# A change to a kernel

A Trainium2 kernel in Tile. Each change is traced through the code before it is run; then its result is given, and at the end why.

## The inputs

From the reference program:

~~~python
D_MODEL = 2048
BATCH = 1
SEQ = 512
DEPTH = 1
HEAD_DIM = 64
MIX_WIDTH = D_MODEL
SWA_WIDTH = 3 * MIX_WIDTH // 8
SWA_HEADS = SWA_WIDTH // HEAD_DIM
SWA_KV_HEADS = SWA_HEADS // 3
SWA_GROUP = SWA_HEADS // SWA_KV_HEADS
WINDOW = 128
SWA_BLOCK = 128
REL_BUCKETS = 32
REL_MAX_DIST = 128
GLA_WIDTH = 3 * MIX_WIDTH // 8
GLA_HEADS = 4
GLA_DV = GLA_WIDTH // GLA_HEADS
GLA_DK = GLA_DV // 2
GLA_LOWRANK = 16
GLA_CHUNK = 64
GATE_NORMALIZER = 16.0
GATE_LOG_MIN = -1.0
SB_WIDTH = MIX_WIDTH - SWA_WIDTH - GLA_WIDTH
SB_HEADS = SB_WIDTH // HEAD_DIM
SB_BLOCK = 128
D_FF = 4 * D_MODEL
RMS_EPS = 1e-6
NEG_INF = -1e30
PROJ_SIZES = (
    SWA_WIDTH, SWA_KV_HEADS * HEAD_DIM, SWA_KV_HEADS * HEAD_DIM,
    GLA_HEADS * GLA_DK, GLA_HEADS * GLA_DK, GLA_WIDTH, GLA_WIDTH, GLA_LOWRANK,
    SB_WIDTH, SB_WIDTH, SB_WIDTH,
)
PROJ_WIDTH = sum(PROJ_SIZES)
kernel_name = 'hybrid_swa_gla_stickbreak_block'
_drawn_inputs = setup_inputs
def setup_inputs(seed: int = 0) -> dict:
    key = jax.random.key(seed)
    ks = jax.random.split(key, 15)
    f32 = jnp.float32
    def nrm(k, shape, scale):
        return jax.random.normal(k, shape, f32) * scale
    def gain(k, shape):
        return 1.0 + 0.05 * jax.random.normal(k, shape, f32)
    return {
        'x': nrm(ks[0], (BATCH, SEQ, D_MODEL), 1.0),
        'norm_mix': gain(ks[1], (DEPTH, D_MODEL)),
        'w_in': nrm(ks[2], (DEPTH, D_MODEL, PROJ_WIDTH), D_MODEL ** -0.5),
        'swa_sinks': nrm(ks[3], (DEPTH, SWA_HEADS), 0.5),
        'rel_bias': nrm(ks[4], (REL_BUCKETS, SWA_HEADS), 0.5),
        'gla_gate_w': nrm(ks[5], (DEPTH, GLA_LOWRANK, GLA_HEADS * GLA_DK), GLA_LOWRANK ** -0.5),
        'gla_gate_b': nrm(ks[6], (DEPTH, GLA_HEADS * GLA_DK), 0.1),
        'gla_norm': gain(ks[7], (DEPTH, GLA_DV)),
        'swa_out_norm': gain(ks[8], (DEPTH, SWA_WIDTH)),
        'sb_out_norm': gain(ks[9], (DEPTH, SB_WIDTH)),
        'w_out': nrm(ks[10], (DEPTH, MIX_WIDTH, D_MODEL), MIX_WIDTH ** -0.5),
        'norm_mlp': gain(ks[11], (DEPTH, D_MODEL)),
        'w_mlp_in': nrm(ks[12], (DEPTH, D_MODEL, D_FF), D_MODEL ** -0.5),
        'w_mlp_out': nrm(ks[13], (DEPTH, D_FF, D_MODEL), D_FF ** -0.5),
        'norm_final': gain(ks[14], (D_MODEL,)),
    }
def setup_inputs(seed=0):
    import zlib
    import numpy as np
    out = dict(_drawn_inputs(seed))
    spreads = {}
    factors = {'swa_sinks': 5.782,
     'gla_gate_b': 4.081,
     'gla_norm': 10.212,
     'sb_out_norm': 7.697,
     'swa_out_norm': 4.263,
     'norm_mlp': 2.99}
    for name, (base, spread) in spreads.items():
        noise = np.random.default_rng([zlib.crc32(name.encode()), seed]).standard_normal(out[name].shape)
        drawn = base * np.exp(spread * noise) if base else spread * noise
        out[name] = __import__('jax').numpy.asarray(drawn.astype(out[name].dtype))
    for name, factor in factors.items():
        out[name] = (out[name] * factor).astype(out[name].dtype)
    return out
~~~

## The kernel

This version passes the check below.

~~~python
import math
from contextlib import ExitStack, nullcontext
import numpy as np
import concourse.bass as bass
import concourse.tile as tile
from concourse import mybir
from concourse._compat import with_exitstack
F32 = mybir.dt.float32
F32R = mybir.dt.float32r
BF16 = mybir.dt.bfloat16
I32 = mybir.dt.int32
AF = mybir.ActivationFunctionType
ALU = mybir.AluOpType
AX = mybir.AxisListType
P = 128
SEQ = 512
NT = SEQ // P
DM = 2048
DFF = 8192
HD = 64
SWA_H = 12
SWA_KV = 4
GLA_H = 4
DK = 96
DV = 192
LR = 16
SB_H = 8
EPS = 1e-6
NEG = -1e30
O_AQ, O_AK, O_AV = 0, 768, 1024
O_BQ, O_BK, O_BV, O_BR, O_LR = 1280, 1664, 2048, 2816, 3584
O_CQ, O_CK, O_CV = 3600, 4112, 4624
def host_constants():
    f = np.float32
    c = np.zeros((P, 4 * P + 2), f)
    i = np.arange(P)
    same = (i[:, None] // 64) == (i[None, :] // 64)
    c[:, 0:P] = np.eye(P, dtype=f)
    c[:, P : 2 * P] = ((i[:, None] <= i[None, :]) & same).astype(f)
    c[:, 2 * P : 3 * P] = ((i[:, None] > i[None, :]) & same).astype(f)
    c[:, 3 * P] = i < 64
    c[:, 3 * P + 1] = i >= 64
    c[:, 3 * P + 2 :] = np.where(i[None, :] >= i[:, None], f(NEG), f(0))
    dist = 255 - np.arange(384)
    inside = (dist >= 0) & (dist < 128)
    d = np.clip(dist, 0, 127)
    ratio = np.log(np.maximum(d, 1).astype(f) / f(16)) / f(math.log(128 / 16))
    large = np.minimum(16 + (ratio * f(16)).astype(np.int32), 31)
    bucket = np.where(d < 16, d, large)
    oh = np.zeros((33, 384), f)
    oh[bucket[inside], np.nonzero(inside)[0]] = 1
    oh[32] = np.where(inside, f(0), f(NEG))
    return c, oh
@with_exitstack
def trunk(ctx, tc, x, norm_mix, w_in, sinks, rel_bias, gate_w, gate_b, gla_norm,
          swa_norm, sb_norm, w_out, norm_mlp, w1, w2, norm_final, hconst, honehot, out):
    nc = tc.nc
    V, S, G, T = nc.vector, nc.scalar, nc.gpsimd, nc.tensor
    S.preload_act_table_set("natural_log_exp_and_others")
    cst = ctx.enter_context(tc.tile_pool(name="cst", bufs=1))
    wp = ctx.enter_context(tc.tile_pool(name="wp", bufs=2))
    tp4 = ctx.enter_context(tc.tile_pool(name="tp4", bufs=4))
    sm = ctx.enter_context(tc.tile_pool(name="sm", bufs=4))
    dp = ctx.enter_context(tc.tile_pool(name="dp", bufs=1, space=bass.MemoryType.DRAM))
    pg = ctx.enter_context(tc.tile_pool(name="pg", bufs=4, space=bass.MemoryType.PSUM))
    pz = ctx.enter_context(tc.tile_pool(name="pz", bufs=4, space=bass.MemoryType.PSUM))
    def bcast(src, n, parts=P):
        return src.rearrange("(o n) -> o n", o=1).broadcast_to([parts, n])
    ident = cst.tile([P, P], F32, name="ident")
    nc.sync.dma_start(ident, hconst[:, 0:P])
    mhalf = cst.tile([P, 4], F32, name="mhalf")
    V.memset(mhalf, -0.5)
    def rsqrt_mean(ss, n, width):
        v = sm.tile([P, n], F32, tag=f"v{n}", name="v")
        V.tensor_scalar(out=v, in0=ss, scalar1=1.0 / width, scalar2=EPS, op0=ALU.mult, op1=ALU.add)
        r = sm.tile([P, n], F32, tag=f"r{n}", name="r")
        G.tensor_tensor(out=r, in0=v, in1=mhalf[:, :n], op=ALU.pow)
        return r
    def split_psum(ps_ap, hi_ap, lo_ap):
        S.activation(hi_ap, ps_ap, AF.Copy)
        V.tensor_tensor(out=lo_ap, in0=ps_ap, in1=hi_ap.bitcast(F32), op=ALU.subtract)
    BANKS = {"z": 2, "o": 2}
    USE = {"tp": "o", "rps": "o", "bps": "o", "z": "z", "wtp": "o", "oC": "o", "lps": "o", "gate": "z", "bcum": "z",
           "blater": "z", "gtp": "o", "sp": "o", "dsp": "z", "oB": "o", "ptp": "o", "oA": "o"}
    def pbank(name):
        tag = USE[name]
        return pz.tile([P, 512], F32, tag=tag, name=name, bufs=BANKS[tag])
    def weights(segs, first=True):
        parts = []
        with tc.high_priority() if first else nullcontext():
            raw = wp.tile([P, 4, 512], F32, tag="raw", name="raw", bufs=2)
            c = 0
            for ap in segs:
                w = ap.shape[1]
                nc.sync.dma_start(raw[:, :, c : c + w], ap.rearrange("(k p) n -> p k n", p=P))
                c += w
            for half in range(2):
                part = raw[:, 2 * half : 2 * half + 2]
                hi = wp.tile([P, 2, 512], F32R, tag="whi", name="whi", bufs=3)
                lo = wp.tile([P, 2, 512], F32R, tag="wlo", name="wlo", bufs=3)
                S.activation(hi, part, AF.Copy)
                V.tensor_tensor(out=lo, in0=part, in1=hi.bitcast(F32), op=ALU.subtract)
                parts.append((hi, lo))
        return parts
    def products(ps, stat, mov, first, last):
        (sh, sl), (mh, ml) = stat, mov
        T.matmul(ps, lhsT=sh, rhs=mh, start=first, stop=False)
        T.matmul(ps, lhsT=sh, rhs=ml, start=False, stop=False)
        T.matmul(ps, lhsT=sl, rhs=mh, start=False, stop=last)
    def gemm_block(groups, acts, orient, evac, ahead=None):
        banks = []
        ng = len(groups)
        for gi, segs in enumerate(groups):
            wt = ahead(gi) if ahead else weights(segs)
            ah, al = acts[gi]
            for j in range(4):
                if gi == 0:
                    banks.append(pg.tile([P, 512], F32, tag="acc", name="acc"))
                js = slice(j * P, (j + 1) * P)
                for k in range(4):
                    wh, wl = wt[k // 2]
                    kk = k % 2
                    first = gi == 0 and k == 0
                    last = gi == ng - 1 and k == 3
                    if orient == "A":
                        products(banks[j], (ah[:, k, js], al[:, k, js]), (wh[:, kk], wl[:, kk]), first, last)
                    else:
                        products(banks[j], (wh[:, kk, js], wl[:, kk, js]), (ah[:, k], al[:, k]), first, last)
                if gi == ng - 1:
                    evac(j, banks[j])
    ph1 = ExitStack()
    hp = ph1.enter_context(tc.tile_pool(name="hp", bufs=4, side="right"))
    p0 = ph1.enter_context(tc.tile_pool(name="p0", bufs=1))
    ps = ph1.enter_context(tc.tile_pool(name="ps", bufs=1))
    p1 = ph1.enter_context(tc.tile_pool(name="p1", bufs=1))
    def new_h(name):
        return (hp.tile([P, 4, 512], F32R, tag="hh", name=name + "h"),
                hp.tile([P, 4, 512], F32R, tag="hl", name=name + "l"))
    def t4k(name, shape):
        return tp4.tile(list(shape), F32, tag="t", name=name)
    def sa(name, shape=(P, 512), dt=F32):
        return ps.tile(list(shape), dt, tag="sa", name=name, bufs=6)
    def sb(name, shape=(P, 384), dt=F32):
        return p0.tile(list(shape), dt, tag="sb", name=name, bufs=6)
    def own(tag, bufs, name, shape=(P, 512), dt=F32):
        pool = ps if tag in ("raw2", "qkh", "v", "bias") else p0 if tag == "bqk" else p1
        return pool.tile(list(shape), dt, tag=tag, name=name, bufs=bufs)
    def raw2(name):
        return own("raw2", 3, name)
    def qkh(name, shape=(P, 512), dt=F32):
        return own("qkh", 6, name, shape, dt)
    def stage(name):
        return own("stage", 3, name)
    def values(name):
        return own("v", 2, name, (P, NT, HD))
    def junk():
        return tp4.tile([P, 512], BF16, tag="junk", name="junk", bufs=2)
    def kgroups(cols):
        return [[w_in[g * 512 : (g + 1) * 512, a:b] for a, b in cols] for g in range(4)]
    gT = cst.tile([P, 16], F32, name="gT")
    nc.sync.dma_start(gT, norm_mix)
    hT = [new_h(f"hT{q}") for q in range(4)]
    ssq = sm.tile([P, NT, 4], F32, tag="ssq", name="ssq")
    cv_groups = kgroups([(O_CV, O_CV + 512)])
    cv_weights = {}
    for q in range(4):
        xs = []
        for t in range(NT):
            xt = [raw2] * 3 + [qkh] * 6 + [stage] * 3 + [sa] * 4
            xt = xt[4 * q + t]("xt")
            nc.sync.dma_start(xt, x[t * P : (t + 1) * P, q * 512 : (q + 1) * 512])
            xs.append(xt)
        if q < 2:
            cv_weights[q] = weights(cv_groups[q], False)
        for a in range(4):
            tp = pbank("tp")
            for t in range(NT):
                T.transpose(out=tp[:, t * P : (t + 1) * P], in_=xs[t][:, a * P : (a + 1) * P], identity=ident)
            g = gT[:, 4 * q + a : 4 * q + a + 1]
            S.activation(hT[q][0][:, a], tp, AF.Copy, scale=g)
            V.scalar_tensor_tensor(out=hT[q][1][:, a], in0=tp, scalar=g, in1=hT[q][0][:, a].bitcast(F32),
                                   op0=ALU.mult, op1=ALU.subtract)
        for t in range(NT):
            S.activation(junk(), xs[t], AF.Square, accum_out=ssq[:, t, q : q + 1])
    ss4 = sm.tile([P, NT], F32, tag="ss4", name="ss4")
    V.reduce_sum(ss4, ssq, axis=AX.X)
    rt = cst.tile([P, NT], F32, name="rt")
    V.tensor_copy(rt, rsqrt_mean(ss4, NT, DM))
    R = p1.tile([P, SEQ], F32, name="R")
    ones = p1.tile([P, P], F32, name="ones")
    V.memset(ones, 1.0)
    def spread_rows():
        rp_ = pbank("rps")
        for t in range(NT):
            diag = sb("diag", (P, P))
            V.tensor_scalar_mul(diag, ident, rt[:, t : t + 1])
            T.matmul(rp_[:, t * P : (t + 1) * P], lhsT=ones, rhs=diag, start=True, stop=True)
        V.tensor_copy(R, rp_)
    dmix = {k: dp.tile([SEQ, w], F32, name=f"dmix{k}") for k, w in ((1536, 512), (0, 512), (512, 256), (768, 256), (1024, 512))}
    ev = [0]
    def scale_out(dst, src, scale):
        ev[0] += 1
        if ev[0] % 2:
            S.activation(dst, src, AF.Copy, scale=scale)
        else:
            V.tensor_scalar_mul(dst, src, scale)
    def copy_out(dst, src):
        ev[0] += 1
        if ev[0] % 2:
            S.copy(dst, src)
        else:
            V.tensor_copy(dst, src)
    def ev_rows(dst):
        def f(j, ps):
            tl = stage("rows")
            scale_out(tl, ps, rt[:, j : j + 1])
            nc.sync.dma_start(dst(j), tl)
        return f
    def ev_cols(dst):
        def f(j, ps):
            tl = stage("cols")
            V.tensor_tensor(out=tl, in0=ps, in1=R, op=ALU.mult)
            nc.sync.dma_start(dst[j], tl)
        return f
    def pipeline(items, stages, between=None):
        state = [dict() for _ in items]
        for step in range(len(items) + len(stages) - 1):
            if between and step in between:
                between[step]()
            for si in range(len(stages) - 1, -1, -1):
                k = step - si
                if 0 <= k < len(items):
                    stages[si](state[k], *items[k])
    QS = HD ** -0.5
    dcv = dp.tile([SEQ, 512], F32, name="dcv")
    dcq, dck = ([dp.tile([P, SEQ], F32, name=f"{n}{j}") for j in range(4)] for n in ("dcq", "dck"))
    def cv_ahead(gi):
        return cv_weights[gi] if gi in cv_weights else weights(cv_groups[gi])
    gemm_block(cv_groups, hT, "A", ev_rows(lambda j: dcv[j * P : (j + 1) * P]), cv_ahead)
    spread_rows()
    con = p1.tile([P, 2 * P + 2], F32, name="con")
    nc.sync.dma_start(con, hconst[:, P : 3 * P + 2])
    tri = con[:, 0:P]
    later = con[:, P : 2 * P]
    ind = con[:, 2 * P : 2 * P + 2]
    negf = sb("negf", (P, P))
    nc.sync.dma_start(negf, hconst[:, 3 * P + 2 :])
    identb = p0.tile([P, P], BF16, name="identb")
    negb = p0.tile([P, P], BF16, name="negb")
    V.tensor_copy(identb, ident)
    V.tensor_copy(negb, negf)
    sinkb = ps.tile([P, SWA_H], F32, name="sinkb")
    nc.sync.dma_start(sinkb, bcast(sinks, SWA_H))
    ggla = p1.tile([P, DV], F32, name="ggla")
    nc.sync.dma_start(ggla, bcast(gla_norm, DV))
    gw2 = p1.tile([33, 384], F32, name="gw2")
    nc.sync.dma_start(gw2[0:16], gate_w)
    nc.sync.dma_start(gw2[16:32], gate_w)
    nc.sync.dma_start(gw2[32:33], gate_b.rearrange("(o n) -> o n", o=1))
    rb = p1.tile([33, SWA_H], F32, name="rb")
    nc.sync.dma_start(rb[0:32], rel_bias)
    V.memset(rb[32:33], 1.0)
    oh = sa("oh", (33, 384))
    nc.sync.dma_start(oh, honehot)
    bps = pbank("bps")
    T.matmul(bps[:SWA_H, :384], lhsT=rb, rhs=oh, start=True, stop=True)
    bv_sb = sa("bv_sb", (SWA_H, 384))
    V.tensor_copy(bv_sb, bps[:SWA_H, :384])
    bdram = dp.tile([SWA_H, P, 384], F32, name="bdram")
    nc.sync.dma_start(bdram, bv_sb.rearrange("h (o c) -> h o c", o=1).broadcast_to([SWA_H, P, 384]))
    gemm_block(kgroups([(O_CQ, O_CQ + 512)]), hT, "W", ev_cols(dcq))
    gemm_block(kgroups([(O_CK, O_CK + 512)]), hT, "W", ev_cols(dck))
    def twice(src):
        raw = raw2("raw2")
        for u in range(2):
            nc.sync.dma_start(raw[u * HD : (u + 1) * HD], src)
        return raw
    def split_q(raw):
        qh = qkh("qh", dt=F32R)
        S.activation(qh, raw, AF.Copy, scale=QS)
        hi = slice(HD, P)
        V.scalar_tensor_tensor(out=qh[hi], in0=raw[hi], scalar=QS, in1=qh[hi].bitcast(F32),
                               op0=ALU.mult, op1=ALU.subtract)
        return qh
    def split_k(raw):
        kh = qkh("kh", dt=F32R)
        kl = qkh("kl", (HD, 512), F32R)
        S.activation(kh, raw, AF.Copy)
        V.tensor_tensor(out=kl, in0=raw[:HD], in1=kh[:HD].bitcast(F32), op=ALU.subtract)
        return kh, kl
    def qk(z, qh, qs, k, ks, last=True):
        kh, kl = k
        T.matmul(z, lhsT=qh[:, qs], rhs=kh[:, ks], start=True, stop=False, skip_group_check=True)
        T.matmul(z, lhsT=qh[:HD, qs], rhs=kl[:, ks], start=False, stop=last, skip_group_check=True)
    hd, oC = {}, {}
    oc = [t4k("oc", (P, 2, 512)) for _ in range(2)]
    def sb_load(st, h, i):
        if i == 0:
            rows = slice(h % 2 * HD, h % 2 * HD + HD)
            v = values("cv")
            hd[h] = [twice(dcq[h // 2][rows]), twice(dck[h // 2][rows]), v]
            nc.sync.dma_start(v, dcv[:, h * HD : (h + 1) * HD].rearrange("(j p) d -> p j d", p=P))
    def sb_split(st, h, i):
        if i == 0:
            q, k, v = hd[h]
            hd[h] = split_q(q), split_k(k), v
    def sb_logits(st, h, i):
        n = (i + 1) * P
        m = max(n, 256)
        z = st["z"] = pbank("z")
        qh, k, _ = hd[h]
        qk(z[:, :m], qh, slice(i * P, n), k, slice(0, m), False)
        T.matmul(z[:, i * P : n], lhsT=identb, rhs=negb, start=False, stop=True, skip_group_check=True)
        e = st["e"] = sa("e")
        S.activation(e[:, :n], z[:, :n], AF.Abs)
        S.activation(e[:, :n], e[:, :n], AF.Exp, scale=-1.0)
        S.activation(e[:, :n], e[:, :n], AF.Ln, bias=1.0)
    def sb_weights(st, h, i):
        n = (i + 1) * P
        z, e = st["z"], st["e"]
        V.scalar_tensor_tensor(out=e[:, :n], in0=z[:, :n], scalar=0.0, in1=e[:, :n], op0=ALU.max, op1=ALU.add)
        c = st["c"] = sa("c")
        rev = slice(n - 1, None, -1)
        V.tensor_tensor_scan(out=c[:, rev], data0=e[:, rev], data1=e[:, rev],
                             initial=0.0, op0=ALU.add, op1=ALU.bypass)
        V.tensor_tensor(out=c[:, :n], in0=z[:, :n], in1=c[:, :n], op=ALU.subtract)
        S.activation(c[:, :n], c[:, :n], AF.Exp)
    def sb_transpose(st, h, i):
        n = (i + 1) * P
        tp = pbank("wtp")
        for j in range(i + 1):
            T.transpose(out=tp[:, j * P : (j + 1) * P], in_=st["c"][:, j * P : (j + 1) * P], identity=ident)
        wT = st["wT"] = sa("wT")
        copy_out(wT[:, :n], tp[:, :n])
    def sb_values(st, h, i):
        u = h % 2
        if i == 0 and u == 0:
            oC[h // 2] = pbank("oC")
        o = oC[h // 2]
        c = i * P + u * HD
        for j in range(i + 1):
            T.matmul(o[:, c : c + HD], lhsT=st["wT"][:, j * P : (j + 1) * P], rhs=hd[h][2][:, j],
                     start=(i == 0 and u == 0 and j == 0), stop=(i == NT - 1 and u == 1 and j == i),
                     skip_group_check=True)
        if u == 1 and i == NT - 1:
            for a in range(2):
                copy_out(oc[a][:, :, h // 2 * P : (h // 2 + 1) * P],
                         o[:, a * 256 : (a + 1) * 256].rearrange("p (i c) -> p i c", i=2))
    pipeline([(h, i) for h in range(SB_H) for i in range(NT)],
             [sb_load, sb_split, sb_logits, sb_weights, sb_transpose, sb_values])
    gsb = sa("gsb")
    nc.sync.dma_start(gsb, bcast(sb_norm, 512))
    ss = sm.tile([P, NT], F32, tag="ss4", name="ss4")
    for i in range(NT):
        S.activation(junk(), oc[i // 2][:, i % 2], AF.Square, accum_out=ss[:, i : i + 1])
    r = rsqrt_mean(ss, NT, 512)
    for i in range(NT):
        o = oc[i // 2][:, i % 2]
        V.scalar_tensor_tensor(out=o, in0=o, scalar=r[:, i : i + 1], in1=gsb, op0=ALU.mult, op1=ALU.mult)
        nc.sync.dma_start(dmix[1536][i * P : (i + 1) * P], o)
    dsil = [dp.tile([P, 768], F32, name=f"dsil{t}") for t in range(NT)]
    dav = dp.tile([SEQ, 256], F32, name="dav")
    def silu_rows(j, ps, c0):
        n = ps.shape[1]
        b, e = own("bqk", 3, "br", (P, 384))[:, :n], own("bv", 3, "sil", (P, 384))[:, :n]
        V.tensor_scalar_mul(b, ps, rt[:, j : j + 1])
        S.activation(e, b, AF.Abs)
        S.activation(e, e, AF.Exp, scale=-1.0)
        S.activation(e, e, AF.Ln, bias=1.0)
        V.scalar_tensor_tensor(out=e, in0=b, scalar=0.0, in1=e, op0=ALU.min, op1=ALU.subtract)
        S.activation(e, e, AF.Exp)
        V.tensor_tensor(out=e, in0=b, in1=e, op=ALU.mult)
        nc.sync.dma_start(dsil[j][:, c0 : c0 + n], e)
    def ev_avr(j, ps):
        a = own("avst", 1, "av", (P, 256))
        S.activation(a, ps[:, :256], AF.Copy, scale=rt[:, j : j + 1])
        nc.sync.dma_start(dav[j * P : (j + 1) * P], a)
        silu_rows(j, ps[:, 256:], 0)
    gemm_block(kgroups([(O_AV, O_AV + 256), (O_BR, O_BR + 256)]), hT, "A", ev_avr)
    def ev_br(j, ps):
        for u in range(2):
            silu_rows(j, ps[:, u * 256 : (u + 1) * 256], 256 + u * 256)
    gemm_block(kgroups([(O_BR + 256, O_BR + 768)]), hT, "A", ev_br)
    lraw = sa("lraw", (P, 16, LR))
    nc.sync.dma_start(lraw, w_in[:, O_LR : O_LR + LR].rearrange("(k p) n -> p k n", p=P))
    lsp = sa("lsp", (P, 16, 2 * LR), F32R)
    S.activation(lsp[:, :, 0:LR], lraw, AF.Copy)
    V.tensor_tensor(out=lsp[:, :, LR:], in0=lraw, in1=lsp[:, :, 0:LR].bitcast(F32), op=ALU.subtract)
    lps = pbank("lps")
    for k in range(16):
        ah, al = hT[k // 4]
        T.matmul(lps[: 2 * LR], lhsT=lsp[:, k], rhs=ah[:, k % 4], start=(k == 0), stop=False)
        T.matmul(lps[: 2 * LR], lhsT=lsp[:, k], rhs=al[:, k % 4], start=False, stop=(k == 15))
    blr = p0.tile([33, 512], F32, tag="blr", name="blr")
    V.memset(blr[32:33], 1.0)
    V.tensor_tensor(out=blr[0:32], in0=lps[0:32], in1=R[0:32], op=ALU.mult)
    dbc = [[dp.tile([P, 512], F32, name=f"dbc{i}{t}") for t in range(NT)] for i in range(3)]
    def b_block(i):
        gemm_block(kgroups([(O_BQ + i * 512, O_BQ + (i + 1) * 512)]), hT, "A", ev_rows(lambda j: dbc[i][j]))
    b_block(0)
    b_block(1)
    def b_rows(tag, name, t, c0):
        tl = own(tag, 3, name, (P, 384))
        a = 0
        while a < 384:
            i, c = divmod(c0 + a, 512)
            n = min(384 - a, 512 - c)
            nc.sync.dma_start(tl[:, a : a + n], dbc[i][t][:, c : c + n])
            a += n
        return tl
    trim = tri.bitcast(I32).rearrange("p (o q) -> p o q", o=1).broadcast_to([P, 4, P])
    gst = [None]
    def gl_load(st, t):
        st["bq"], st["bk"] = b_rows("bqk", "bq", t, 0), b_rows("bqk", "bk", t, 384)
    def gl_gates(st, t):
        ts = slice(t * P, (t + 1) * P)
        zp = pbank("gate")
        T.matmul(zp[:, :384], lhsT=blr[:, ts], rhs=gw2, start=True, stop=True)
        g = sb("g")
        S.activation(g, zp[:, :384], AF.Abs)
        S.activation(g, g, AF.Exp, scale=-1.0)
        S.activation(g, g, AF.Ln, bias=1.0)
        V.scalar_tensor_tensor(out=g, in0=zp[:, :384], scalar=0.0, in1=g, op0=ALU.min, op1=ALU.subtract)
        V.tensor_scalar(out=g, in0=g, scalar1=1.0 / 16.0, scalar2=-1.0, op0=ALU.mult, op1=ALU.max)
        bp = pbank("bcum")
        T.matmul(bp[:, :384], lhsT=tri, rhs=g, start=True, stop=True)
        qd, ki, ke = st["qd"], st["ki"], st["ke"] = sb("qd"), sb("ki"), sb("ke")
        S.activation(qd, bp[:, :384], AF.Exp)
        S.activation(ki, bp[:, :384], AF.Exp, scale=-1.0)
        V.scalar_tensor_tensor(out=qd, in0=st["bq"], scalar=DK ** -0.5, in1=qd, op0=ALU.mult, op1=ALU.mult)
        G.tensor_tensor(out=ki, in0=st["bk"], in1=ki, op=ALU.mult)
        lp = pbank("blater")
        T.matmul(lp[:, :384], lhsT=later, rhs=g, start=True, stop=True)
        for h in range(GLA_H):
            T.matmul(lp[:DK, 384 + 2 * h : 386 + 2 * h], lhsT=g[:, h * DK : (h + 1) * DK], rhs=ind, start=True, stop=True)
        S.activation(ke, lp[:, :384], AF.Exp)
        dec = st["dec"] = sm.tile([P, 8], F32, tag="dec", name="dec")
        S.activation(dec[:DK], lp[:DK, 384:392], AF.Exp)
        G.tensor_tensor(out=ke, in0=st["bk"], in1=ke, op=ALU.mult)
    def gl_scores(st, t):
        if t:
            load_v(st, t)
        for nm in ("qd", "ki"):
            tp = pbank("gtp")
            for h in range(GLA_H):
                T.transpose(out=tp[:DK, h * P : (h + 1) * P], in_=st[nm][:, h * DK : (h + 1) * DK], identity=ident)
            dT = st[nm + "T"] = t4k("dT", (P, 512))
            copy_out(dT[:DK], tp[:DK])
        sp = pbank("sp")
        for h in range(GLA_H):
            hs = slice(h * P, (h + 1) * P)
            T.matmul(sp[:, hs], lhsT=st["kiT"][:DK, hs], rhs=st["qdT"][:DK, hs], start=True, stop=True)
        sc = st["sc"] = sa("sc")
        G.memset(sc, 0.0)
        V.copy_predicated(sc.rearrange("p (h q) -> p h q", q=P), trim, sp.rearrange("p (h q) -> p h q", q=P))
    def load_v(st, t):
        st["bv"] = b_rows("bv", "bva", t, 768), b_rows("bv", "bvb", t, 1152)
    def gl_values(st, t):
        if t == 0:
            load_v(st, t)
        prev = []
        ke, dec, qdT, sc = (st[n] for n in ("ke", "dec", "qdT", "sc"))
        for c in range(2):
            state = gst[0]
            prev.append(state)
            if t == NT - 1 and c == 1:
                break
            cs = slice(c * 64, c * 64 + 64)
            new = tp4.tile([DK, 768], F32, tag="t1", name="st", bufs=2)
            for pr, vt in enumerate(st["bv"]):
                dsp = pbank("dsp")
                for u in range(2):
                    h = 2 * pr + u
                    us = slice(u * DV, (u + 1) * DV)
                    T.matmul(dsp[:DK, us], lhsT=ke[cs, h * DK : (h + 1) * DK], rhs=vt[cs, us], start=True, stop=True)
                for u in range(2):
                    h = 2 * pr + u
                    hv = slice(h * DV, (h + 1) * DV)
                    us = slice(u * DV, (u + 1) * DV)
                    if state is None:
                        V.tensor_copy(new[:, hv], dsp[:DK, us])
                    else:
                        V.scalar_tensor_tensor(out=new[:, hv], in0=state[:, hv], scalar=dec[:DK, 2 * h + c : 2 * h + c + 1],
                                               in1=dsp[:DK, us], op0=ALU.mult, op1=ALU.add)
            gst[0] = new
        ssb = sm.tile([P, GLA_H], F32, tag="ssb", name="ssb")
        ob = []
        for pr, vt in enumerate(st["bv"]):
            o = pbank("oB")
            for u in range(2):
                h = 2 * pr + u
                us = slice(u * DV, (u + 1) * DV)
                hv = slice(h * DV, (h + 1) * DV)
                T.matmul(o[:, us], lhsT=sc[:, h * P : (h + 1) * P], rhs=vt[:, us], start=(u == 0), stop=False,
                         skip_group_check=True)
                for c in range(2):
                    if prev[c] is not None:
                        cs = slice(c * 64, c * 64 + 64)
                        T.matmul(o[cs, us], lhsT=qdT[:DK, h * P + c * 64 : h * P + c * 64 + 64], rhs=prev[c][:, hv],
                                 start=False, stop=(u == 1 and c == 1), skip_group_check=True)
            for u in range(2):
                h = 2 * pr + u
                S.activation(junk()[:, :DV], o[:, u * DV : (u + 1) * DV], AF.Square, accum_out=ssb[:, h : h + 1])
            obp = own("ob", 3, "ob", (P, 384))
            V.tensor_copy(obp, o[:, :384])
            ob.append(obp)
        st["ob"], st["r"] = ob, rsqrt_mean(ssb, GLA_H, DV)
        st["sil"] = own("gsil", 1, "sil", (P, 768))
        nc.sync.dma_start(st["sil"], dsil[t])
    def gl_out(st, t):
        ts = slice(t * P, (t + 1) * P)
        for h in range(GLA_H):
            a = st["ob"][h // 2][:, h % 2 * DV : h % 2 * DV + DV]
            V.scalar_tensor_tensor(out=a, in0=a, scalar=st["r"][:, h : h + 1], in1=ggla, op0=ALU.mult, op1=ALU.mult)
        for pr in range(2):
            a = st["ob"][pr]
            G.tensor_tensor(out=a, in0=a, in1=st["sil"][:, pr * 384 : (pr + 1) * 384], op=ALU.mult)
        nc.sync.dma_start(dmix[768][ts], st["ob"][0][:, :256])
        nc.sync.dma_start(dmix[1024][ts, :128], st["ob"][0][:, 256:])
        nc.sync.dma_start(dmix[1024][ts, 128:], st["ob"][1])
    pipeline([(t,) for t in range(NT)], [gl_load, gl_gates, gl_scores, gl_values, gl_out],
             {3: lambda: b_block(2)})
    daqk = [[dp.tile([P, SEQ], F32, name=f"daqk{half}{j}") for j in range(4)] for half in range(2)]
    def aqk_block(half):
        gemm_block(kgroups([(O_AQ + 384 * half, O_AQ + 384 * half + 384), (O_AK + 128 * half, O_AK + 128 * half + 128)]),
                   hT, "W", ev_cols(daqk[half]))
    aqk_block(0)
    oa = [t4k("oa", (P, 768)) for _ in range(NT)]
    kv, qb, sw, oA = {}, {}, {}, {}
    def sw_load(st, h, ip):
        if ip:
            return
        g = h // 3
        blk = daqk[h // 6]
        if h % 3 == 0:
            v = values("av")
            kv[g] = [twice(blk[3][g % 2 * HD : (g % 2 + 1) * HD]), v]
            nc.sync.dma_start(v, dav[:, g * HD : (g + 1) * HD].rearrange("(j p) d -> p j d", p=P))
        bias = own("bias", 2, "bias", (P, 256))
        bsrc = bdram[h]
        nc.sync.dma_start(bias, bass.AP(bsrc.tensor, bsrc.offset + P - 1, [[383, P], [1, 256]]))
        qb[h] = [twice(blk[h % 6 // 2][h % 2 * HD : (h % 2 + 1) * HD]), bias]
    def sw_split(st, h, ip):
        if ip:
            return
        g = h // 3
        if h % 3 == 0:
            kv[g][0] = split_k(kv[g][0])
        qb[h][0] = split_q(qb[h][0])
    def sw_logits(st, h, ip):
        if h % 2 == 0 and ip == 0:
            sw[h // 2] = [sm.tile([P, NT, 2], F32, tag=n, name=n, bufs=3) for n in ("mx", "nm", "den")]
        mx, nm, den = sw[h // 2]
        qh, bias = qb[h]
        z = pbank("z")
        L = st["L"] = sa("L")
        for u in range(2):
            i = 2 * ip + u
            k0 = max(i - 1, 0) * P
            qk(z[:, u * 256 : (u + 1) * 256], qh, slice(i * P, (i + 1) * P), kv[h // 3][0], slice(k0, k0 + 256))
        for u in range(2):
            i = 2 * ip + u
            n = 256 if i else P
            us = slice(u * 256, u * 256 + n)
            V.tensor_tensor_reduce(out=L[:, us], in0=z[:, us], in1=bias[:, 256 - n :], scale=1.0,
                                   scalar=sinkb[:, h : h + 1], op0=ALU.add, op1=ALU.max,
                                   accum_out=mx[:, i, h % 2 : h % 2 + 1])
        ii = slice(2 * ip, 2 * ip + 2)
        V.tensor_scalar_mul(nm[:, ii, h % 2], mx[:, ii, h % 2], -1.0)
    def sw_probs(st, h, ip):
        mx, nm, den = sw[h // 2]
        hu = slice(h % 2, h % 2 + 1)
        for u in range(2):
            i = 2 * ip + u
            us = slice(u * 256, u * 256 + (256 if i else P))
            S.activation(st["L"][:, us], st["L"][:, us], AF.Exp, bias=nm[:, i, hu], accum_out=den[:, i, hu])
    def sw_transpose(st, h, ip):
        tp = pbank("ptp")
        pT = st["pT"] = sa("pT")
        for u in range(2):
            for j in range(2 if ip + u else 1):
                s = u * 256 + j * P
                T.transpose(out=tp[:, s : s + P], in_=st["L"][:, s : s + P], identity=ident)
        if ip:
            S.copy(pT, tp)
        else:
            S.copy(pT[:, :P], tp[:, :P])
            S.copy(pT[:, 256:], tp[:, 256:])
    def sw_values(st, h, ip):
        hu, hq = h % 2, h // 2
        if hu == 0 and ip == 0:
            oA[hq] = pbank("oA")
        o = oA[hq]
        v = kv[h // 3][1]
        for u in range(2):
            i = 2 * ip + u
            c = i * P + hu * HD
            for j in range(2 if i else 1):
                s = u * 256 + j * P
                T.matmul(o[:, c : c + HD], lhsT=st["pT"][:, s : s + P], rhs=v[:, max(i - 1, 0) + j],
                         start=(hu == 0 and i == 0 and j == 0), stop=(hu == 1 and i == NT - 1 and j == 1),
                         skip_group_check=True)
        if hu == 0 or ip == 0:
            return
        mx, nm, den = sw[hq]
        es = sm.tile([P, NT, 2], F32, tag="es", name="es")
        pair = sinkb[:, h - 1 : h + 1].rearrange("p (o a) -> p o a", o=1).broadcast_to([P, NT, 2])
        V.tensor_tensor(out=es, in0=pair, in1=mx, op=ALU.subtract)
        S.activation(es, es, AF.Exp)
        V.tensor_tensor(out=es, in0=es, in1=den, op=ALU.add)
        V.reciprocal(es, es)
        for i in range(NT):
            V.tensor_tensor(out=oa[i][:, hq * P : (hq + 1) * P].rearrange("p (a d) -> p a d", a=2),
                            in0=o[:, i * P : (i + 1) * P].rearrange("p (a d) -> p a d", a=2),
                            in1=es[:, i].rearrange("p (a o) -> p a o", o=1).broadcast_to([P, 2, HD]), op=ALU.mult)
    pipeline([(h, ip) for h in range(SWA_H) for ip in range(2)],
             [sw_load, sw_split, sw_logits, sw_probs, sw_transpose, sw_values],
             {12: lambda: aqk_block(1)})
    gswa = [sa("gswa", (P, 384)) for _ in range(2)]
    for c in range(2):
        nc.sync.dma_start(gswa[c], bcast(swa_norm[c * 384 : (c + 1) * 384], 384))
    ss = sm.tile([P, NT, 2], F32, tag="ss8", name="ss8")
    for i in range(NT):
        for c in range(2):
            S.activation(junk()[:, :384], oa[i][:, c * 384 : (c + 1) * 384], AF.Square, accum_out=ss[:, i, c : c + 1])
    ssr = sm.tile([P, NT], F32, tag="ss4", name="ss4")
    V.reduce_sum(ssr, ss, axis=AX.X)
    r = rsqrt_mean(ssr, NT, 768)
    for i in range(NT):
        for c in range(2):
            o = oa[i][:, c * 384 : (c + 1) * 384]
            V.scalar_tensor_tensor(out=o, in0=o, scalar=r[:, i : i + 1], in1=gswa[c], op0=ALU.mult, op1=ALU.mult)
        nc.sync.dma_start(dmix[0][i * P : (i + 1) * P], oa[i][:, :512])
        nc.sync.dma_start(dmix[512][i * P : (i + 1) * P], oa[i][:, 512:])
    ph1.close()
    s1 = ctx.enter_context(tc.tile_pool(name="s1", bufs=16, side="right", reuse_waits="tile"))
    s3 = ctx.enter_context(tc.tile_pool(name="s3", bufs=5, side="right", reuse_waits="tile"))
    s2 = ctx.enter_context(tc.tile_pool(name="s2", bufs=9, side="right", reuse_waits="tile"))
    rp = ctx.enter_context(tc.tile_pool(name="rp", bufs=2, reuse_waits="tile"))
    def slot(pool, name, shape, dt=F32):
        return pool.tile(list(shape), dt, tag="s", name=name)
    nbank = [-1]
    def bank(name):
        if nbank[0] < 0:
            if name != "Y":
                return pg.tile([P, 512], F32, tag="acc", name=name)
            nbank[0] = 4
        ring = [(pg, "acc", 4)] * 4 + [(pz, t, n) for t, n in BANKS.items() for _ in range(n)]
        pool, tag, bufs = ring[nbank[0] % 8]
        nbank[0] += 1
        return pool.tile([P, 512], F32, tag=tag, name=name, bufs=bufs)
    def add(out_, a, b, eng=G):
        eng.tensor_tensor(out=out_, in0=a, in1=b, op=ALU.add)
    def sub(out_, a, b, eng=G):
        eng.tensor_tensor(out=out_, in0=a, in1=b, op=ALU.subtract)
    ORDER = ("A11", "S1", "S2", "A12", "S3", "S4", "A22")
    ORDER0 = ("A11", "A12", "S1", "S2", "S4", "S3", "A22")
    def t_operands(quad, order):
        b11, b12, b21, b22 = ([quad(i, j, h) for h in range(2)] for i in (1, 2) for j in (1, 2))
        shape = [P, b11[0].shape[1], b11[0].shape[2]]
        def diff(o, a, b):
            for h in range(2):
                sub(o[h], a[h], b[h])
        t1 = []
        src = {"A11": b11, "S1": t1, "S2": b11, "A12": b21, "S3": b12, "S4": b22, "A22": b21}
        for p in order:
            with tc.high_priority():
                res = []
                for half in src[p]:
                    hi = wp.tile(shape, F32R, tag="whi", name="whi", bufs=3)
                    lo = wp.tile(shape, F32R, tag="wlo", name="wlo", bufs=3)
                    S.activation(hi, half, AF.Copy)
                    V.tensor_tensor(out=lo, in0=half, in1=hi.bitcast(F32), op=ALU.subtract)
                    res.append((hi, lo))
                if p == order[order.index("S1") - 1]:
                    t1.extend(tp4.tile(shape, F32, tag="t1", name="t1", bufs=2) for _ in range(2))
                    diff(t1, b12, b11)
                    diff(b12, b22, b12)
                    diff(b11, b22, t1)
                if p == max("S1", "A12", key=order.index):
                    diff(b21, b21, b11)
            yield p, res
    def raw_tiles(srcs):
        res = []
        with tc.high_priority():
            for i, ap in enumerate(srcs):
                raw = (wp, rp)[i // 2].tile([P, 4, 512], F32, tag="raw", name="raw", bufs=2)
                nc.sync.dma_start(raw, ap.rearrange("(k p) n -> p k n", p=P))
                res.append(raw)
        return res
    def strassen(quad, sops, mm, nb, after, order=ORDER, before=None, by_rows=False):
        X = Y = Z = None
        for p, wt in t_operands(quad, order):
            if before:
                before(p)
            if p == "A11":
                X = dst = [bank("X") for _ in range(nb)]
            elif p == "S1":
                Z = dst = [bank("Z") for _ in range(nb)]
            elif p == "A12":
                Y = dst = [bank("Y") for _ in range(nb)]
            else:
                dst = Z if p == "S4" else X
            starts = p in ("A11", "S1", "A12")
            for us in ((0,), (1,)) if by_rows and p == order[-1] else ((0, 1),):
                for h in range(2):
                    mm(dst, sops[p], wt[h], h, h == 0 and starts, us)
                after(p, X, Y, Z, us)
    def row_group(acc, sops, wsrc, k1, k2, done=None, order=ORDER):
        for np_ in range(2):
            raws = raw_tiles([wsrc[k : k + 512, n * 1024 + np_ * 512 : n * 1024 + np_ * 512 + 512]
                              for k in (k1, k2) for n in range(2)])
            def quad(i, j, h):
                return raws[2 * (i - 1) + j - 1][:, 2 * h : 2 * h + 2]
            def mm(dst, s, wt, h, start, rows):
                (sh, sl, _), (wh, wl) = s, wt
                for u in rows:
                    us = slice(u * P, (u + 1) * P)
                    for k in range(2):
                        kc = 2 * h + k
                        T.matmul(dst[u], lhsT=sh[:, kc, us], rhs=wh[:, k], start=start and k == 0, stop=False, skip_group_check=True)
                        T.matmul(dst[u], lhsT=sh[:, kc, us], rhs=wl[:, k], start=False, stop=False, skip_group_check=True)
                        T.matmul(dst[u], lhsT=sl[:, kc, us], rhs=wh[:, k], start=False, stop=h == 1 and k == 1, skip_group_check=True)
            def after(p, X, Y, Z, rows):
                todo = {"A11": (X, 0, 0), "S1": (Z, 1, 1), "S2": (X, 0, 1), "A12": (Y, 0, 0),
                        "S3": (X, 1, 1), "S4": (Z, 0, 1), "A22": (X, 1, 0)}[p]
                bk, th, nh = todo
                for u in rows:
                    a = acc[2 * th + u][nh][:, np_ * 512 : np_ * 512 + 512]
                    V.tensor_tensor(out=a, in0=bk[u], in1=a, op=ALU.add)
                if done:
                    done(p, np_, rows)
            strassen(quad, sops, mm, 2, after, order, by_rows=done and np_)
    places = [(s1, s1, True)] * 7 + [(s1, s2, True)] + [(s2, s2, True)] * 3
    def new_op():
        pool = places.pop(0)
        return slot(pool[0], "sh", (P, 4, 256), F32R), slot(pool[1], "sl", (P, 4, 256), F32R), pool
    def will_free(*names_ops):
        places.extend(op[2] for op in names_ops)
    def split_bank(ps, hi, lo):
        S.activation(hi, ps, AF.Copy)
        V.tensor_tensor(out=lo, in0=ps, in1=hi.bitcast(F32), op=ALU.subtract)
    def nat_transpose(nat, op, u):
        ps = bank("tp")
        for k in range(4):
            T.transpose(out=ps[:, k * P : (k + 1) * P], in_=nat[:, k * P : (k + 1) * P], identity=ident)
        us = slice(u * P, (u + 1) * P)
        split_bank(ps.rearrange("p (k q) -> p k q", q=P), op[0][:, :, us], op[1][:, :, us])
    def load_acc(src):
        rows = []
        acc_pool = {(2, 0): s2, (3, 0): s2, (1, 1): s1}
        for t in range(NT):
            rows.append([slot(acc_pool.get((t, nh), s3), "acc", (P, 1024)) for nh in range(2)])
            for nh in range(2):
                nc.sync.dma_start(rows[t][nh], src(t, nh))
        return rows
    def s_operands(a, put, spare, eng, order=ORDER):
        def each(f, o, x, y):
            for u, tiles in enumerate(zip(o, x, y)):
                f(*tiles, eng[u % len(eng)])
        t = []
        for p in order:
            if p == "S1":
                each(sub, a[1, 1], a[1, 1], a[2, 1])
                each(add, a[2, 1], a[2, 1], a[2, 2])
            elif p == "S2":
                t.extend(spare())
                each(sub, t, a[2, 2], a[1, 1])
            elif p == "S4":
                each(sub, a[1, 2], a[1, 2], t)
            put(p, {"A11": a[1, 1], "S1": a[2, 1], "S2": t, "A12": a[1, 2], "S3": a[1, 1],
                    "S4": a[1, 2], "A22": a[2, 2]}[p])
            yield p
    QUADS = ((1, 1), (2, 1), (2, 2), (1, 2))
    def mixed_operands(k1, k2, tile_=lambda n: tp4.tile([P, 2, 512], F32, tag="t", name=n)):
        a, sops = {}, {}
        for i, j in QUADS:
            n = tile_("nat")
            k0, c0 = (k1, k2)[j - 1], 0
            while c0 < 512:
                src = dmix[k0 + c0]
                w = src.shape[1]
                nc.sync.dma_start(n[:, :, c0 : c0 + w], src[(i - 1) * 256 : i * 256].rearrange("(u p) c -> p u c", p=P))
                c0 += w
            a[i, j] = [n]
        def put(name, tiles):
            op = sops[name] = new_op()
            for u in range(2):
                nat_transpose(tiles[0][:, u], op, u)
        list(s_operands(a, put, lambda: [tile_("nat")], (G if k1 else V,)))
        will_free(*(sops[p] for p in ORDER))
        return sops
    with tc.high_priority():
        sops = mixed_operands(1536, 1024, lambda n: slot(s3, n, (P, 2, 512)))
    acc = load_acc(lambda t, nh: x[t * P : (t + 1) * P, nh * 1024 : (nh + 1) * 1024])
    row_group(acc, sops, w_out, 1536, 1024)
    sops = mixed_operands(0, 512)
    dx2 = [[dp.tile([P, 1024], F32, name=f"dx2{t}{nh}") for nh in range(2)] for t in range(NT)]
    gml = []
    for nh in range(2):
        g = tp4.tile([P, 1024], F32, tag="t", name="gml")
        nc.sync.dma_start(g, bcast(norm_mlp[nh * 1024 : (nh + 1) * 1024], 1024))
        gml.append(g)
    up_ops = {}
    xsq = [sm.tile([P, 4], F32, tag="ssq4", name="xsq") for _ in range(NT)]
    quad = {(th + 1, nh + 1): [acc[2 * th + u][nh] for u in range(2)] for th in range(2) for nh in range(2)}
    places.extend([(s2, s2, False), (s3, s1, False), (s3, s3, False)])
    def put2(name, tiles):
        ops = up_ops[name] = [new_op(), new_op()]
        for u in range(2):
            for h in range(2):
                nat_transpose(tiles[u][:, h * 512 : (h + 1) * 512], ops[h], u)
    hn = [tp4.tile([P, 1024], F32, tag="t", name="hn") for _ in range(2)]
    def row_scale(sq, t):
        ss = sm.tile([P, 1], F32, tag="ss", name="ss")
        V.reduce_sum(ss, sq[t], axis=AX.X)
        return rsqrt_mean(ss, 1, DM)
    def norm_rows(t):
        r = row_scale(xsq, t)
        for nh in range(2):
            q = quad[t // 2 + 1, nh + 1][t % 2]
            if t % 2 == 0:
                S.activation(q, q, AF.Copy, scale=r)
            else:
                V.tensor_scalar_mul(q, q, r)
    FINAL = {"A12": (0, 0), "S3": (1, 1), "S4": (0, 1), "A22": (1, 0)}
    def squares(sq, t, nh, np_):
        junk = tp4.tile([P, 512], BF16, tag="junk", name="junk", bufs=2)
        S.activation(junk, acc[t][nh][:, np_ * 512 : np_ * 512 + 512], AF.Square,
                     accum_out=sq[t][:, 2 * np_ + nh : 2 * np_ + nh + 1])
    def x2_done(p, np_, rows):
        if p not in FINAL:
            return
        th, nh = FINAL[p]
        cs = slice(np_ * 512, np_ * 512 + 512)
        for u in rows:
            t = 2 * th + u
            squares(xsq, t, nh, np_)
            nc.sync.dma_start(dx2[t][nh][:, cs], acc[t][nh][:, cs])
            dst = hn[u] if p == "A22" else acc[t][nh]
            eng = V if np_ else G
            eng.tensor_tensor(out=dst[:, cs], in0=acc[t][nh][:, cs], in1=gml[nh][:, cs], op=ALU.mult)
        if np_ and p == "S4":
            norm_rows(0)
            norm_rows(1)
    quad[2, 1] = hn
    row_group(acc, sops, w_out, 0, 512, x2_done, ORDER0)
    up_gen = s_operands(quad, put2, lambda: [acc[2 + u][0] for u in range(2)], (V, G), ORDER0)
    def up_operand(p):
        assert next(up_gen) == p
        if p == "A12":
            norm_rows(2)
            norm_rows(3)
    NG = DFF // 1024
    da = [dp.tile([1024, SEQ], F32, name=f"da{g}") for g in range(NG)]
    for b in range(DFF // 512):
        raws = raw_tiles([w1[k * 512 : (k + 1) * 512, b * 512 : (b + 1) * 512] for k in range(4)])
        def wquad(i, j, h):
            return raws[2 * (i - 1) + h][:, :, (j - 1) * 256 : j * 256]
        def mm(dst, s, wt, h, start, rows):
            (sh, sl, _), (wh, wl) = s[h], wt
            for j in range(2):
                js = slice(j * P, (j + 1) * P)
                o = dst[0][:, j * 256 : (j + 1) * 256]
                for k in range(4):
                    T.matmul(o, lhsT=wh[:, k, js], rhs=sh[:, k], start=start and j == 0 and k == 0, stop=False, skip_group_check=True)
                    T.matmul(o, lhsT=wh[:, k, js], rhs=sl[:, k], start=False, stop=False, skip_group_check=True)
                    T.matmul(o, lhsT=wl[:, k, js], rhs=sh[:, k], start=False, stop=h == 1 and k == 3, skip_group_check=True)
        ot = [tp4.tile([P, 2, 512], F32, tag="t", name="ot") for _ in range(2)]
        def view(th, nh):
            return ot[nh][:, :, th * 256 : (th + 1) * 256]
        def finish(th, nh):
            v = view(th, nh)
            G.tensor_tensor(out=v, in0=v, in1=v, op=ALU.mult)
        def after(p, X, Y, Z, rows):
            bk = {"S1": Z, "S4": Z, "A12": Y}.get(p, X)[0].rearrange("p (j q) -> p j q", j=2)
            th, nh, first = {"A11": (0, 0, 1), "S1": (1, 1, 1), "S2": (0, 1, 1), "A12": (0, 0, 0),
                             "S3": (1, 1, 0), "S4": (0, 1, 0), "A22": (1, 0, 1)}[p]
            v = view(th, nh)
            if p == "A22":
                S.activation(v, bk, AF.Relu)
            elif first:
                S.copy(v, bk)
            else:
                V.tensor_tensor(out=v, in0=bk, in1=v, op=ALU.add)
                S.activation(v, v, AF.Relu)
            if not first or p == "A22":
                finish(th, nh)
        strassen(wquad, up_ops, mm, 1, after, *((ORDER0, up_operand) if b == 0 else ()))
        for nh in range(2):
            r0 = b % 2 * 512 + nh * 256
            nc.sync.dma_start(da[b // 2][r0 : r0 + 256].rearrange("(j p) q -> p j q", p=P), ot[nh])
    fsq = [sm.tile([P, 4], F32, tag="ssq4", name="fsq") for _ in range(NT)]
    gfin = []
    def finish_rows(t):
        r = row_scale(fsq, t)
        for nh in range(2):
            a = acc[t][nh]
            if nh == 0:
                S.activation(a, a, AF.Copy, scale=r)
            else:
                V.tensor_scalar_mul(a, a, r)
            nc.sync.dma_start(out[t * P : (t + 1) * P, nh * 1024 : (nh + 1) * 1024], a)
    def y_done(p, np_, rows):
        if p not in FINAL:
            return
        th, nh = FINAL[p]
        cs = slice(np_ * 512, np_ * 512 + 512)
        for u in rows:
            t = 2 * th + u
            squares(fsq, t, nh, np_)
            eng = V if np_ and p == "A22" else G
            a = acc[t][nh][:, cs]
            eng.tensor_tensor(out=a, in0=a, in1=gfin[nh][:, cs], op=ALU.mult)
            if np_ and p == "A22":
                finish_rows(t)
        if np_ and p == "S3":
            finish_rows(0)
            finish_rows(1)
    will_free(*(op for p in ORDER for op in up_ops[p]))
    places = [pool for pool in places if pool[2]]
    def down_operands(g):
        a, sops = {}, {}
        for i, j in QUADS:
            if g == 0 and j == 2:
                v = slot(s2, "av", (P, 4, 256))
            else:
                v = tp4.tile([P, 4, 256], F32, tag="t", name="av")
            k0 = (j - 1) * 512
            nc.sync.dma_start(v, da[g][k0 : k0 + 512, (i - 1) * 256 : i * 256].rearrange("(k p) q -> p k q", p=P))
            a[i, j] = [v]
        def put(name, tiles):
            op = sops[name] = new_op()
            S.activation(op[0], tiles[0], AF.Copy)
            V.tensor_tensor(out=op[1], in0=tiles[0], in1=op[0].bitcast(F32), op=ALU.subtract)
        list(s_operands(a, put, lambda: [tp4.tile([P, 4, 256], F32, tag="t", name="av")], (G,)))
        will_free(*(sops[p] for p in ORDER))
        return sops
    for g in range(NG):
        sops = down_operands(g)
        if g == 0:
            acc = load_acc(lambda t, nh: dx2[t][nh])
        if g == NG - 1:
            pool = places.pop(0)
            for nh in range(2):
                gt = slot(pool[nh], "gfin", (P, 1024))
                nc.sync.dma_start(gt, bcast(norm_final[nh * 1024 : (nh + 1) * 1024], 1024))
                gfin.append(gt)
        row_group(acc, sops, w2, g * 1024, g * 1024 + 512, *((y_done, ORDER0) if g == NG - 1 else ()))
_INS = ['x', 'norm_mix', 'w_in', 'swa_sinks', 'rel_bias', 'gla_gate_w', 'gla_gate_b', 'gla_norm',
        'swa_out_norm', 'sb_out_norm', 'w_out', 'norm_mlp', 'w_mlp_in', 'w_mlp_out', 'norm_final']
def kernel(**inputs):
    import concourse.bacc as _bacc
    from concourse.bass_utils import run_bass_kernel_spmd as _run
    nc = _bacc.Bacc("TRN2", target_bir_lowering=False, num_devices=1)
    arrays, args = {}, []
    def add(name, a):
        arrays[name] = a
        args.append(nc.dram_tensor(name, a.shape, mybir.dt.from_np(a.dtype), kind="ExternalInput").ap())
    for name in _INS:
        a = np.ascontiguousarray(inputs[name])
        if name not in ("rel_bias", "norm_final"):
            a = a[0]
        if name == "norm_mix":
            a = a.reshape(16, P).T
        add(f"in_{name}", np.ascontiguousarray(a))
    c, oh = host_constants()
    add("const_masks", c)
    add("const_buckets", oh)
    args.append(nc.dram_tensor("out", (SEQ, DM), F32, kind="ExternalOutput").ap())
    with tile.TileContext(nc, schedule_with_timeline_sim=True) as tc:
        trunk(tc, *args)
    r = _run(nc, [arrays], core_ids=[0])
    return np.asarray(r.results[0]["out"]).reshape(1, SEQ, DM)
~~~

## The check

Each version is built for the chip and then run in the instruction-level simulator with its race detector on. The run must end, and the outputs must be finite and agree with the reference within bounds. A version can fail by a data race, a semaphore race, a deadlock, NaN or inf, wrong values, a read of memory that it has not written, or a refusal by the build. The simulator fills memory that was never written with NaN and refuses most reads of bytes that still belong to an earlier tile. Tile gives a tile its slot at its first write; tiles of one tag take their slots in the order in which the code first writes them, while other ready work may be reordered; a deadlock over slots is found when the kernel is built. The race detector takes semaphore waits and drains, with what follows from them, as order. Queue order serves between TensorE's matmuls and transposes, except in the row-tile case below; on another engine it does not order a compute instruction's write after an earlier compute instruction's read, whatever the distance. It also counts as data races, when nothing orders them, two engines on one PSUM bank and 32-partition quadrant, reads included; two matmuls from different row tiles of one tiling mode into one bank and quadrant; and two Pool instructions in which different Q7 cores both read or both write the same 16 partitions, the cores being counted from each operand's start partition. A wait on an engine's compute instruction covers its earlier compute instructions. Most reads of SBUF or PSUM bytes last written under another tensor's name are refused, padding included.

## Change 1, to the kernel above

~~~diff
--- before.py
+++ after.py
@@ -82,6 +82,7 @@
     BANKS = {"z": 2, "o": 2}
     USE = {"tp": "o", "rps": "o", "bps": "o", "z": "z", "wtp": "o", "oC": "o", "lps": "o", "gate": "z", "bcum": "z",
            "blater": "z", "gtp": "o", "sp": "o", "dsp": "z", "oB": "o", "ptp": "o", "oA": "o"}
+    SLOTS = {"e": "se", "c": "sc", "wT": "sw", "L": "se", "pT": "sw"}
     def pbank(name):
         tag = USE[name]
         return pz.tile([P, 512], F32, tag=tag, name=name, bufs=BANKS[tag])
@@ -139,7 +140,8 @@
     def t4k(name, shape):
         return tp4.tile(list(shape), F32, tag="t", name=name)
     def sa(name, shape=(P, 512), dt=F32):
-        return ps.tile(list(shape), dt, tag="sa", name=name, bufs=6)
+        tag = SLOTS.get(name, "sc")
+        return ps.tile(list(shape), dt, tag=tag, name=name, bufs=2)
     def sb(name, shape=(P, 384), dt=F32):
         return p0.tile(list(shape), dt, tag="sb", name=name, bufs=6)
     def own(tag, bufs, name, shape=(P, 512), dt=F32):
@@ -166,8 +168,7 @@
     for q in range(4):
         xs = []
         for t in range(NT):
-            xt = [raw2] * 3 + [qkh] * 6 + [stage] * 3 + [sa] * 4
-            xt = xt[4 * q + t]("xt")
+            xt = sa("eecw"[t].replace("w", "wT")) if q == 3 else ([raw2] * 3 + [qkh] * 6 + [stage] * 3)[4 * q + t]("xt")
             nc.sync.dma_start(xt, x[t * P : (t + 1) * P, q * 512 : (q + 1) * 512])
             xs.append(xt)
         if q < 2:
~~~

### Trace

1. Hunk by hunk. Hunk 1 adds a dict `SLOTS` that maps the names "e", "L" to tag "se", "wT", "pT" to "sw", and "c" to "sc". Hunk 2 changes `sa` in pool `ps`: one tag "sa" with `bufs=6` becomes three tags with `bufs=2`, any unlisted name falling to "sc". Hunk 3 changes the choice of the x tiles: for q=3 `sa("eecw"[t].replace("w", "wT"))`, otherwise a 12-entry list.

2. Indexing in hunk 3. For q=0..2 the index `4*q+t` runs 0..11, and the list holds 3+6+3=12 entries, so 11 is in range. At q=3 the conditional never evaluates the list. The names are e, e, c, wT, giving two "se", one "sc" and one "sw". All four x tiles of q=3 are live together until the transposes and the Square; no tag exceeds its two slots.

3. Space and collisions. Each of the three tags has a largest tile of 512 fp32 = 2048 bytes per partition: `lsp` is 16*32*4 = 2048, `lraw` is 1024, `oh` and `gswa` are 1536. Three tags times two slots is 12288 bytes, exactly the former six slots. The other tags in `ps` are "raw2", "qkh", "v", "bias" and sinkb's own, so no tag merges by accident.

4. Stick-breaking pipeline, "se" and "sc". Does a third tile of a tag ever need a slot whose readers come later in the code? Stages run deepest first. e(0) is written in `sb_logits` at step 2 and last read by the scan in `sb_weights` at step 3. Within step 3, `sb_weights` of item 0 precedes `sb_logits` of item 1, so one e is live at a time. c(0) is written at step 3 and read by `T.transpose` at step 4, ahead of `sb_weights` of item 1. A middle trip, step 18, runs values(13), transpose(14), weights(15), logits(16): the same relation. At the tail, item 31 has c at step 34, transposed at 35. Two slots suffice throughout.

5. "sw" in that pipeline. wT(n) is written at step n+4 and read by `sb_values` at n+5, which runs before the next transpose stage. The earlier x tile of the tag was read by TensorE and ScalarE long before. One live tile, two slots.

6. Window attention needs more. L(n) is written in `sw_logits` at step n+2, exponentiated at n+3, transposed at n+4. L(2) is first written at step 4; is L(0) finished by then? At step 4 the order is transpose(0), probs(1), logits(2), so the last reader of L(0) precedes L(2) in the code. Two slots are exactly enough. At the middle, `aqk_block(1)` is placed before step 12's stages and uses no `sa` tile. At the end, item 23's L comes at step 25 after transpose(21). pT lives from n+4 to n+5, as wT does.

7. "sc" users outside the pipelines, in first-write order: x tile, `oh`, `bv_sb`, the c tiles, `gsb`, `lraw`, `lsp`, four `sc`, two `gswa`. `bv_sb` needs the x tile's slot, whose readers are earlier; `oh` sits in the other slot while the matmul reads it. `lraw` and `lsp` coexist as two. `sc`(0) at step 2 takes `lraw`'s slot, read only by the split. `sc`(t) is read by `gl_values` at step t+3, before `gl_scores` of t+1. Both `gswa` are live together, again two, after the last `sc` reader.

8. Cross-tag deadlock. For each of the three new tags, each tile's predecessor two back has all its accessors earlier in the code than the new first write. If the earliest unissued instruction first writes a tile of these tags, it can therefore always get its slot, whatever moved ahead of it.

9. Slot reuse as a race. e is written by ScalarE after VectorE's last read; c and L by VectorE after TensorE's reads; wT and pT after TensorE's reads. Tile derives these waits from the accessors. The x slots pass to `e` and `wT` on ScalarE after a ScalarE read; the release also covers those readers, and such a gap spans whole gemm phases.

10. Unwritten bytes. At ip=0 L columns 128..255 are never written, but `sw_transpose` reads only 0..127 and 256..511; pT copies the same parts and `sw_values` reads those. c and wT are read only over `:n`. No read changed extent.

11. Weighing: no fault found. The riskiest place is L's two slots, closed by `range(len(stages) - 1, -1, -1)`, which runs the transpose of item n before the logits of n+2. The arithmetic is unchanged, so the forecast is a pass.

Verdict before the run: it passes the check (chance of passing: 93 in 100).

### Result

The version passed the check.

## Why change 1 passed

A near version deadlocked:

~~~text
DeadlockException: Deadlock detected!
Tile xt_259 (needed by I-260, InstDMACopy from kernel.py::173) is waiting for a slot of tag 'sc' of pool 'ps' (bufs=2); all of that tag's slots are held by xt_255, xt_257.
Tile tp_277 (needed by I-278, InstMatmult from kernel.py::180) is waiting for a slot of tag 'o' of pool 'pz' (bufs=2); all of that tag's slots are held by tp_263, tp_270.
Tile whi_599 (needed by I-601, InstActivation from kernel.py::102) is waiting for a slot of tag 'whi' (without tag= or offset=, a tile's tag is its name) of pool 'wp' (bufs=3); all of that tag's slots are held by whi_484, whi_488, whi_595.
[cut]
~~~

From that version to this one:

~~~diff
--- before.py
+++ after.py
@@ -169,6 +169,5 @@
         xs = []
         for t in range(NT):
-            xt = [raw2] * 3 + [qkh] * 6 + [stage] * 3 + [sa] * 4
-            xt = xt[4 * q + t]("xt")
+            xt = sa("eecw"[t].replace("w", "wT")) if q == 3 else ([raw2] * 3 + [qkh] * 6 + [stage] * 3)[4 * q + t]("xt")
             nc.sync.dma_start(xt, x[t * P : (t + 1) * P, q * 512 : (q + 1) * 512])
             xs.append(xt)
~~~

The place most likely to break was the fourth group of x tiles. With six shared slots cut into three tags of two, the q=3 load needs four tiles live together: each transpose bank reads `xs[t]` for all four t, and the `AF.Square` reads of the same tiles come after all four banks.

The line `sa("eecw"[t].replace("w", "wT")) if q == 3` spreads them as two "se", one "sc" and one "sw", so no tag needs a third slot.

In the near version `[sa] * 4` was called with "xt". That name is not in `SLOTS`, so `SLOTS.get(name, "sc")` put all four in "sc" with `bufs=2`. The message shows it: xt_259 waits for "sc", held by xt_255 and xt_257, whose last readers come after transposes that need xt_259. The waits of tp_277 and whi_599 likely follow from that jam.

The rule comes from the message and the stated slot behaviour: a tile waits until a slot of its own tag is released, and other tags' free slots do not count.

In the pipelines two slots suffice because `range(len(stages) - 1, -1, -1)` runs deep stages first. "L" is tightest: transpose of item n precedes the logits of n+2.

The trace in hindsight. The forecast was right, and step 2 decided it by counting two "se", one "sc" and one "sw" for q=3. Steps 4 to 8 recount correctly, with step 6 the tightest.

Step 9 is too broad. "c and L by VectorE after TensorE's reads" fails at the phase changes: the first two L tiles take slots left by the last `e` tiles, whose last reader is VectorE's scan, and an early `c` takes the slot of `bv_sb`, read by the `bdram` DMA. "wT and pT after TensorE's reads" fails for the first wT in the slot of the q=3 x tile, last read by ScalarE's Square, as the step's own next lines say. Those lines are themselves too narrow in "pass to `e` and `wT` on ScalarE". The x tile in "sc" passes to `bv_sb`, written by VectorE. `copy_out` alternates engines: after the four `dcv` rows the first wT is written by ScalarE and the second, whose predecessor two back is the x tile, by VectorE.

The pass settles these reuses in the simulator only; a run on a chip is not run.

To carry over. When one shared tag is split into smaller tags, count for each tag how many tiles are live together, including one-off borrowers such as the x tiles whose name falls to the default tag.
